# A change to a kernel

A Trainium2 kernel in Tile. Each change is traced through the code before it is run; then its result is given, and at the end why.

## The inputs

From the reference program:

~~~python
D_MODEL = 1024
BATCH = 1
SEQ = 256
DEPTH = 4
GRID_W = 64
CTX_LEN = 256
N_MIXERS = 3
ROPE_THETA = 10000.0
NORM_EPS = 1e-6
Q_BLOCK = 128
GQA_HEAD_DIM = 128
GQA_Q_HEADS = D_MODEL // 64
GQA_KV_HEADS = GQA_Q_HEADS // 2
GQA_GROUP = GQA_Q_HEADS // GQA_KV_HEADS
HGRN_DK = 128
HGRN_DV = 128
HGRN_HEADS = D_MODEL // HGRN_DK
HGRN_WIDTH = HGRN_HEADS * HGRN_DK
HGRN_CHUNK = 64
MLA_HEADS = D_MODEL // 64
MLA_NOPE = 64
MLA_ROPE = 32
MLA_V = 64
MLA_Q_LORA = 3 * D_MODEL // 4
MLA_KV_LORA = D_MODEL // 4
D_FF = 3 * D_MODEL
CONV_W = 3
N_GQA = (DEPTH + 2) // 3
N_HGRN = (DEPTH + 1) // 3
N_MLA = DEPTH // 3
kernel_name = 'hybrid_gqa_hgrn2_mla_convffn_prefix_dit'
~~~

The reference program's inputs, by name, type and shape:

~~~text
x: float32 [1, 256, 1024]
c: float32 [1, 1024]
ctx: float32 [1, 256, 1024]
c_ctx: float32 [1024]
w_ada: float32 [4, 1024, 6144]
b_ada: float32 [4, 6144]
norm_mix: float32 [4, 1024]
norm_ffn: float32 [4, 1024]
ffn_w_in: float32 [4, 1024, 6144]
ffn_conv_w: float32 [4, 3, 6144]
ffn_conv_b: float32 [4, 6144]
ffn_w_out: float32 [4, 3072, 1024]
gqa_w_in: float32 [2, 1024, 4096]
gqa_q_norm: float32 [2, 128]
gqa_k_norm: float32 [2, 128]
gqa_w_out: float32 [2, 2048, 1024]
hgrn_w_in: float32 [1, 1024, 5120]
hgrn_out_norm: float32 [1, 128]
hgrn_w_out: float32 [1, 1024, 1024]
hgrn_lower_bounds: float32 [4, 1024]
mla_w_in: float32 [1, 1024, 1056]
mla_q_norm: float32 [1, 768]
mla_kv_norm: float32 [1, 256]
mla_w_qb: float32 [1, 768, 1536]
mla_w_kvb: float32 [1, 256, 2048]
mla_w_out: float32 [1, 1024, 1024]
final_norm: float32 [1024]
~~~

## The kernel

This version passes the check below. Parts that the changes do not touch are left out, as marked.

~~~python
import concourse.bass as bass
import concourse.tile as tile
from concourse import mybir
F32 = mybir.dt.float32
F32R = mybir.dt.float32r
U8 = mybir.dt.uint8
AF = mybir.ActivationFunctionType
ALU = mybir.AluOpType
AX = mybir.AxisListType
PSUM = bass.MemoryType.PSUM
P = 128
D = 1024
SEQ = 256
T = 512
KD = D // P
DEPTH = 4
EPS = 1e-6
N_RAW = 6
LOOKAHEAD = 2
class Fake:
    def __getattr__(self, name):
        return self
    def __call__(self, *a, **k):
        return self
    def __getitem__(self, i):
        return self
    def __enter__(self):
        return self
    def __exit__(self, *a):
        return False
    def __iter__(self):
        return iter(())
    def __add__(self, o):
        return 0
    __radd__ = __add__
class Pair:
    def __init__(self, hi, lo):
        self.hi, self.lo = hi, lo
def view(t, off, dims):
    return bass.AP(tensor=t.tensor, offset=t.offset + off, ap=[list(t.ap[0])] + [list(d) for d in dims])
class Kernel:
# ... lines 42 to 55 left out
    def nm(self, base):
        self.names += 1
        return f"{base}_{self.phase}_{self.names}"
    def S(self, dt=F32R, what="s"):
        return self.spool.tile([P, 2, 512], dt, tag="s", name=self.nm(what))
    def pair(self, w=512, what="s"):
        if w == 512:
            t = self.S(what=what)
            return Pair(t[:, 0, :], t[:, 1, :])
        if self.half is None:
            t = self.S(what=what)
            self.half = Pair(t[:, 1, :w], t[:, 1, w:])
            return Pair(t[:, 0, :w], t[:, 0, w:])
        p, self.half = self.half, None
        return p
    def hook(self):
        if self.hooks:
            for f in self.hooks.pop(0):
                f()
    def flush(self):
        while self.hooks:
            self.hook()
    def TT(self, what="t"):
        return self.tpool.tile([P, 512], F32, tag="t", name=self.nm(what))
    def M(self, n=16):
        return self.mpool.tile([P, 16], F32, tag="m", name=self.nm("m"))
    def PS(self, what="ps"):
        return self.ppool.tile([P, 512], F32, tag="ps", name=self.nm(what))
    def want(self, key, ap, n):
        if self.fake:
            self.log.append((key, ap, n))
            return Fake(), Fake()
        i = self.n_got
        assert self.order[i][0] == key, (key, self.order[i][0])
        self.pump(self.look + 1)
        self.n_got += 1
        return self.splits.pop(i)
    def raw(self):
        return self.rpool.tile([P, 1024], F32, tag="raw", name=self.nm("raw"))
    def load(self):
        while self.n_dma < len(self.order) and self.raw_out < N_RAW - 2:
            key, ap, n = self.order[self.n_dma]
            t = self.raw()
            self.nc.sync.dma_start(out=t[:, :n], in_=ap)
            self.raws[self.n_dma] = t
            self.n_dma += 1
            self.raw_out += 1
    def pump(self, ahead):
        self.load()
        while self.n_split < len(self.order) and len(self.splits) < ahead:
            i = self.n_split
            key, ap, n = self.order[i]
# ... lines 108 to 116 left out
    def mm3(self, out, n, wh, wl, xh, xl):
        mm = self.nc.tensor.matmul
        for k in range(n):
            mm(out, wh(k), xh(k), start=(k == 0), stop=False)
            mm(out, wl(k), xh(k), start=False, stop=False)
            mm(out, wh(k), xl(k), start=False, stop=(k == n - 1))
    def split_from(self, pair, src, w=512, rows=P):
        hi, lo = pair.hi[:rows, :w], pair.lo[:rows, :w]
        self.nc.scalar.activation(hi, src, AF.Copy)
        self.nc.vector.tensor_tensor(out=lo, in0=src, in1=hi.bitcast(F32), op=ALU.subtract)
    def rstd_tokens(self, sums, nt, n):
        v, r = self.M(), self.M()
        self.nc.vector.tensor_scalar(out=v[:, :nt], in0=sums, scalar1=1.0 / n, scalar2=EPS, op0=ALU.mult, op1=ALU.add)
        self.nc.gpsimd.tensor_tensor(out=r[:, :nt], in0=v[:, :nt], in1=self.mhalf[:, :nt], op=ALU.pow)
        return r
    def token_sums(self, sq, tiles):
        ps = self.PS("sums")
        for i, t in enumerate(tiles):
            self.nc.tensor.matmul(ps[:, i:i + 1], sq[:, t * P:(t + 1) * P], self.ones[:, 0:1], start=True, stop=True)
        return ps
    def rows_of(self, r, nt):
        d = self.TT("rowst")
        ps = self.PS("rows")
        for i in range(nt):
            self.nc.vector.tensor_scalar(out=d[:, i * P:(i + 1) * P], in0=self.ident, scalar1=r[:, i:i + 1], scalar2=None, op0=ALU.mult)
            self.nc.tensor.matmul(ps[:, i * P:(i + 1) * P], self.ones, d[:, i * P:(i + 1) * P], start=True, stop=True)
        return ps
    def setup(self):
        nc, io, cp = self.nc, self.io, self.cpool
        def const(name, shape, dt=F32):
            return cp.tile(shape, dt, name=name)
        self.ident = const("ident", [P, P])
        self.ones = const("ones", [P, P])
        self.mhalf = const("mhalf", [P, 16])
        self.sel = const("sel", [P, 8])
        self.cc = const("cc", [P, KD, 32])
        self.x = [const(f"x{k}", [P, T]) for k in range(KD)]
        self.cb = const("cb", [P, 2, D])
        self.bada = const("bada", [P, DEPTH, 48])
        self.gains = const("gains", [P, 2 * DEPTH + 1, KD])
        self.conv = const("conv", [P, DEPTH, 48, 4])
        self.mod = const("mod", [P, DEPTH, 6, KD, 2])
        self.mA = const("mA", [P, 2 * DEPTH, KD, 2])
        self.cosT = const("cosT", [P, SEQ])
        self.sinT = const("sinT", [P, SEQ])
        self.cosK = const("cosK", [P, 2, P])
        self.sinK = const("sinK", [P, 2, P])
        self.kg = [const(f"kg{j}", [P, P]) for j in range(2)]
        self.qg = const("qg", [P, 2])
        self.cosM = const("cosM", [P, SEQ])
        self.sinM = const("sinM", [P, SEQ])
        self.mg = const("mg", [P, 8])
        self.masks32 = const("masks32", [P, 5, 32], U8)
        self.mask6 = const("mask6", [P, P], U8)
        self.mask5 = const("mask5", [P, P])
        self.id32 = const("id32", [P, 32])
        self.og = const("og", [P, P])
        self.hlb = const("hlb", [P, 8, DEPTH])
        self.lb = const("lb", [P, 8, 2])
        nc.vector.memset(self.ones, 1.0)
        nc.vector.memset(self.mhalf, -0.5)
        nc.scalar.dma_start(out=self.cc, in_=io["cc"])
        nc.scalar.activation(self.cc, self.cc, AF.Silu)
        for k in range(KD):
            nc.scalar.dma_start(out=self.x[k], in_=io["x"][k])
        for t, n in ((self.sel, "sel"), (self.bada, "b_ada"), (self.gains, "gains"), (self.ident, "ident")):
            nc.scalar.dma_start(out=t, in_=io[n])
# ... lines 184 to 197 left out
        nc.gpsimd.dma_start(out=m[:, :160], in_=io["masks32"])
        nc.gpsimd.dma_start(out=m[:, 160:288], in_=io["mask6"])
        nc.gpsimd.tensor_copy(self.masks32.rearrange("p a b -> p (a b)"), m[:, :160])
        nc.gpsimd.tensor_copy(self.mask6, m[:, 160:288])
        self.lower_bounds()
    def lower_bounds(self):
        nc = self.nc
        h = self.hlb
        mx, e, sm = self.M(), self.TT(), self.M()
        ev = e[:, :8 * DEPTH].rearrange("p (a b) -> p a b", b=DEPTH) if not self.fake else e
        nc.vector.tensor_reduce(out=mx[:, :8], in_=h, axis=AX.X, op=ALU.max)
        bc = mx[:, :8].unsqueeze(2).broadcast_to([P, 8, DEPTH]) if not self.fake else mx
        nc.vector.tensor_tensor(out=ev, in0=h, in1=bc, op=ALU.subtract)
        nc.scalar.activation(ev, ev, AF.Exp)
        nc.vector.tensor_reduce(out=sm[:, :8], in_=ev, axis=AX.X, op=ALU.add)
        rc = self.M()
        nc.vector.reciprocal(rc[:, :8], sm[:, :8])
        bc = rc[:, :8].unsqueeze(2).broadcast_to([P, 8, DEPTH]) if not self.fake else rc
        nc.vector.tensor_tensor(out=ev, in0=ev, in1=bc, op=ALU.mult)
        cs = self.M()
        nc.vector.tensor_tensor(out=cs[:, :8], in0=ev[:, :, 0], in1=ev[:, :, 1], op=ALU.add)
        nc.vector.tensor_tensor(out=self.lb[:, :, 0], in0=cs[:, :8], in1=ev[:, :, 0], op=ALU.subtract)
        nc.vector.tensor_scalar(out=self.lb[:, :, 1], in0=self.lb[:, :, 0], scalar1=-1.0, scalar2=1.0, op0=ALU.mult, op1=ALU.add)
    def ada_load(self, i):
        if i < DEPTH * 6 * KD:
            self.ada_raw[i] = self.raw()
            self.nc.sync.dma_start(out=self.ada_raw[i], in_=self.io["w_ada"][i])
    def ada_first(self):
        nc = self.nc
        self.ada_raw = {}
        self.ada_load(0)
        self.ada_load(1)
        for blk in range(2):
            ps = self.PS("ada")
            for k in range(KD):
                i = blk * KD + k
                raw = self.ada_raw.pop(i)
                for g in range(4):
                    nc.tensor.matmul(ps[32 * g:32 * g + 32, :256], self.cc[:, k, :], raw[:, g * 256:(g + 1) * 256],
                                     start=(k == 0), stop=(k == KD - 1), tile_position=(0, 32 * g))
                self.ada_load(i + 2)
                if i == 8:
                    self.ada_end(0, 0, ev)
                yield
            ev = self.TT("ada")
            nc.scalar.activation(ev[:, :256], ps[:, :256], AF.Copy)
        self.ada_end(0, 1, ev)
    def ada_end(self, layer, blk, ev):
        nc = self.nc
        ps = self.PS("adaE")
        for j in range(2):
            nc.tensor.matmul(ps[:, j * 8:(j + 1) * 8], ev[:, j * P:(j + 1) * P], self.sel, start=True, stop=True)
        if self.fake:
            return
        out = self.mod[:, layer, blk].rearrange("p (g j) s -> p j g s", j=2)
        b = self.bada[:, layer, blk * 8:(blk + 1) * 8].rearrange("p (g j) -> p j g", j=2).unsqueeze(3).broadcast_to([P, 2, 4, 2])
        nc.vector.tensor_tensor(out=out, in0=ps[:, :16].rearrange("p (j g s) -> p j g s", j=2, g=4), in1=b, op=ALU.add)
        self.mod_gain(layer, blk)
    def mod_gain(self, layer, blk):
        if blk in (1, 4) and not self.fake:
            w = 2 * layer + (blk == 4)
            gn = self.gains[:, w, :].unsqueeze(2).broadcast_to([P, KD, 2])
            self.nc.vector.scalar_tensor_tensor(out=self.mA[:, w], in0=self.mod[:, layer, blk], scalar=1.0, in1=gn, op0=ALU.add, op1=ALU.mult)
    def ada_steps(self):
        nc = self.nc
        for i in range(2 * KD, DEPTH * 6 * KD):
            layer, blk, k = i // (6 * KD), i // KD % 6, i % KD
            if k == 0:
                acc = [self.M(), self.M()]
            raw = self.ada_raw.pop(i)
            for hf in range(2):
                c = slice(hf * 512, (hf + 1) * 512)
                for s in range(2):
                    nc.vector.scalar_tensor_tensor(out=self.TT("adaj") if s == 0 else raw[:, c], in0=raw[:, c], scalar=1.0, in1=self.cb[:, s, c],
                                                   op0=ALU.mult, op1=ALU.mult, accum_out=acc[hf][:, 2 * k + s:2 * k + s + 1])
                    if (hf, s) == (1, 1):
                        self.ada_load(i + 2)
                        if k == KD - 1:
                            self.ada_sum(layer, blk, acc)
                    yield
        while True:
            yield
    def ada_sum(self, layer, blk, acc):
        if self.fake:
            return
        nc = self.nc
        out = self.mod[:, layer, blk]
        a = [z.rearrange("p (k s) -> p k s", s=2) for z in acc]
        b = self.bada[:, layer, blk * 8:(blk + 1) * 8].unsqueeze(2).broadcast_to([P, KD, 2])
        nc.vector.tensor_tensor(out=out, in0=a[0], in1=a[1], op=ALU.add)
        nc.vector.tensor_tensor(out=out, in0=out, in1=b, op=ALU.add)
        self.mod_gain(layer, blk)
    def vec(self, layer, blk, k, s):
        return self.mod[:, layer, blk, k, s:s + 1]
    def ada(self, n=1):
        for _ in range(n):
            next(self.ada_it)
    def squares(self, k, s, S):
        nc = self.nc
        c = slice(s * SEQ, (s + 1) * SEQ)
        if k == 0:
            nc.scalar.activation(S[:, c], self.x[k][:, c], AF.Square)
        else:
            q = self.TT("sqt")
            nc.scalar.activation(q[:, c], self.x[k][:, c], AF.Square)
            nc.vector.tensor_tensor(out=S[:, c], in0=S[:, c], in1=q[:, c], op=ALU.add)
    def make_h(self, layer, ffn, s, S, h):
        nc = self.nc
        c0 = s * SEQ
        c = slice(c0, c0 + SEQ)
        w = 2 * layer + ffn
        box = []
        def stats():
            sums = self.token_sums(S, (2 * s, 2 * s + 1))
            box.append(self.rstd_tokens(sums[:, :2], 2, D))
        def rows():
            box.append(self.rows_of(box[0], 2))
        def tiles():
            rb = box[1]
            for k in range(KD):
                t = self.TT("ht")[:, :SEQ]
                a, b = self.mA[:, w, k, s:s + 1], self.vec(layer, 3 * ffn, k, s)
                hi, lo = h[k].hi[:, c], h[k].lo[:, c]
                nc.vector.scalar_tensor_tensor(out=t, in0=self.x[k][:, c], scalar=a, in1=rb[:, :SEQ], op0=ALU.mult, op1=ALU.mult)
                nc.scalar.activation(hi, t, AF.Identity, bias=b)
                nc.vector.scalar_tensor_tensor(out=lo, in0=t, scalar=b, in1=hi.bitcast(F32), op0=ALU.add, op1=ALU.subtract)
        return stats, rows, tiles
    def add_to_stream(self, layer, blk, m, ps, streams, S):
        nc = self.nc
        for s in streams:
            c = slice(s * SEQ, (s + 1) * SEQ)
            nc.vector.scalar_tensor_tensor(out=self.x[m][:, c], in0=ps[:, c], scalar=self.vec(layer, blk, m, s), in1=self.x[m][:, c],
                                           op0=ALU.mult, op1=ALU.add)
            if S is not None:
                self.squares(m, s, S)
    def out_tiles(self, layer, blk, tiles, ns, S=None, tail=0, after=None):
        n = len(tiles) - tail
        for m, get in tiles[:n]:
            f = get()
            ps = self.PS("out")
            f(ps[:, :ns * SEQ], 0, ns * SEQ)
            self.add_to_stream(layer, blk, m, ps, range(ns), S)
            self.hook()
        rest = [(m, get()) for m, get in tiles[n:]]
        for s in range(ns):
            for m, f in rest:
                ps = self.PS("out")
                f(ps[:, s * SEQ:(s + 1) * SEQ], s * SEQ, (s + 1) * SEQ)
                self.add_to_stream(layer, blk, m, ps, (s,), S)
                self.hook()
            if after:
                after(s)
    def weights_f(self, key, ap, x, nk=KD, step=P, off=0, got=None):
        hi, lo = got or self.want(key, ap, nk * step)
        w = lambda z: (lambda k: z[:, k * step + off:k * step + off + P])
        def f(out, c0, c1):
            self.mm3(out, nk, w(hi), w(lo), lambda k: x[k].hi[:, c0:c1], lambda k: x[k].lo[:, c0:c1])
        return f
    def proj_f(self, key, ap, x, w=T, nk=KD):
        f = self.weights_f(key, ap, x, nk)
        ps = self.PS("pf")
        f(ps[:, :w], 0, w)
        return ps
    def proj_f_first(self, items, x, ns):
        fs = [self.weights_f(key, ap, x) for key, ap in items]
        out = [self.PS("pf") for _ in items]
        for s in range(ns):
            if s or ns == 1:
                self.flush()
            for f, ps in zip(fs, out):
                f(ps[:, s * SEQ:(s + 1) * SEQ], s * SEQ, (s + 1) * SEQ)
                self.hook()
        return out
    def mm_t(self, out, hi, lo, x, t, i, n):
        mm = self.nc.tensor.matmul
        c = slice(t * P, (t + 1) * P)
        for kk in range(2):
            k = 2 * i + kk
            wh, wl = hi[:, kk * 512:(kk + 1) * 512], lo[:, kk * 512:(kk + 1) * 512]
            mm(out, x[k].hi[:, c], wh, start=(k == 0), stop=False)
            mm(out, x[k].hi[:, c], wl, start=False, stop=False)
            mm(out, x[k].lo[:, c], wh, start=False, stop=(k == 2 * n - 1))
    def proj_t(self, name, aps, x, out):
        n = len(aps)
        out += [self.PS("pt") for _ in range(4)]
        for i in range(n):
            hi, lo = self.want(name + (i,), aps[i], 1024)
            for t in range(4):
                self.mm_t(out[t], hi, lo, x, t, i, n)
                yield
    def proj_t_first(self, name, aps, x):
        n = len(aps)
        ws = [self.want(name + (i,), aps[i], 1024) for i in range(n)]
        out = [self.PS("pt") for _ in range(4)]
        for s in range(2):
            if s:
                self.flush()
            for i in range(n):
                for t in (2 * s, 2 * s + 1):
                    self.mm_t(out[t], *ws[i], x, t, i, n)
                    self.hook()
        return out
    def ffn_tile(self, layer, j, ps, ns):
        nc = self.nc
        u = self.TT("cvt")
        w = self.conv[:, layer, j]
        nc.scalar.activation(u[:, :ns * SEQ], ps[:, :ns * SEQ], AF.Identity, bias=w[:, 3:4], scale=w[:, 1:2])
        if self.fake:
            return u
        uv = u[:, :ns * SEQ].rearrange("p (s t) -> p s t", s=ns)
        pv = ps[:, :ns * SEQ].rearrange("p (s t) -> p s t", s=ns)
        nc.vector.scalar_tensor_tensor(out=uv[:, :, 1:], in0=pv[:, :, :SEQ - 1], scalar=w[:, 0:1], in1=uv[:, :, 1:], op0=ALU.mult, op1=ALU.add)
        nc.vector.scalar_tensor_tensor(out=uv[:, :, :SEQ - 1], in0=pv[:, :, 1:], scalar=w[:, 2:3], in1=uv[:, :, :SEQ - 1], op0=ALU.mult, op1=ALU.add)
        return u
    def ffn(self, layer, h, ns, after):
        nc = self.nc
        w = ns * SEQ
        S = None
        old = None
        io = self.io
        def item(f, side):
            return ("fi", layer, side, f), io["ffn_w_in"][layer * 48 + side * 24 + f]
        def out_tile(p, g, m):
            return m, lambda: self.weights_f(("fo", layer, p, m), io["ffn_w_out"][(layer * 3 + p) * KD + m], g)
        first = self.proj_f_first([item(f, side) for f in range(3) for side in range(2)][:5], h, ns)
        for p in range(3):
            g = []
            for j in range(KD):
                f = p * KD + j
                us = []
                for side in range(2):
                    ps = first[2 * f + side] if 2 * f + side < 5 else self.proj_f(*item(f, side), h, w)
                    us.append(self.ffn_tile(layer, side * 24 + f, ps, ns))
                    self.ada(4)
                a, v = us
                nc.scalar.activation(a[:, :w], a[:, :w], AF.Silu)
                nc.vector.tensor_tensor(out=v[:, :w], in0=a[:, :w], in1=v[:, :w], op=ALU.mult)
                gp = self.pair(w, "g")
                self.split_from(gp, v[:, :w], w)
                g.append(gp)
                if old is not None:
                    self.out_tiles(layer, 5, [out_tile(p - 1, old, j)], ns)
            old = g
        S = self.TT("S")
        self.out_tiles(layer, 5, [out_tile(2, old, m) for m in range(KD)], ns, S, tail=5 if ns > 1 else 0, after=lambda s: after(s, S, 1))
    def scores(self, q, kt, rows, r, streams):
        nc = self.nc
        mm = nc.tensor.matmul
        res = []
        def group(out, qt, c0, c1):
            qh, ql = q.hi[:rows, qt * P:(qt + 1) * P], q.lo[:rows, qt * P:(qt + 1) * P]
            mm(out, qh, kt.hi[:rows, c0:c1], start=True, stop=False)
            mm(out, ql, kt.hi[:rows, c0:c1], start=False, stop=False)
            mm(out, qh, kt.lo[:rows, c0:c1], start=False, stop=True)
        todo = []
        for qt in range(2):
            ps = self.PS("S")
            group(ps, qt, 0, T)
            todo.append((ps, ((qt, 0, T),)))
        if streams > 1:
            ps = self.PS("S")
            for i in range(2):
                group(ps[:, i * SEQ:(i + 1) * SEQ], 2 + i, SEQ, T)
            todo.append((ps, ((2, 0, SEQ), (3, SEQ, T))))
        n = 4 if streams > 1 else 2
        m, nb, sm = self.M(), self.M(), self.M()
        for ps, parts in todo:
            for qt, a, b in parts:
                nc.vector.tensor_reduce(out=m[:, qt:qt + 1], in_=ps[:, a:b], axis=AX.X, op=ALU.max)
        nc.vector.scalar_tensor_tensor(out=nb[:, :n], in0=m[:, :n], scalar=-1.0, in1=r[:, :n], op0=ALU.mult, op1=ALU.mult)
        for ps, parts in todo:
            p = self.TT("p")
            for qt, a, b in parts:
                nc.scalar.activation(p[:, a:b], ps[:, a:b], AF.Exp, bias=nb[:, qt:qt + 1], scale=r[:, qt:qt + 1], accum_out=sm[:, qt:qt + 1])
            res.append(p)
        rc = self.M()
        nc.vector.reciprocal(rc[:, :n], sm[:, :n])
        for p, (ps, parts) in zip(res, todo):
            for qt, a, b in parts:
                if streams > 1 or qt:
                    nc.vector.tensor_scalar(out=p[:, a:b], in0=p[:, a:b], scalar1=rc[:, qt:qt + 1], scalar2=None, op0=ALU.mult)
                else:
                    nc.scalar.activation(p[:, a:b], p[:, a:b], AF.Copy, scale=rc[:, qt:qt + 1])
        return res
    def transposed(self, ps_list, split):
        nc = self.nc
        out = []
        for half in range(2):
            pt = self.PS("PT")
            for b in range(2):
                for i in range(2):
                    kb = 2 * half + b
                    nc.tensor.transpose(pt[:, b * SEQ + i * P:b * SEQ + (i + 1) * P], ps_list[i][:, kb * P:(kb + 1) * P], self.ident)
            out.append(pt)
        if len(ps_list) > 2:
            pt = self.PS("PT")
            for b in range(2):
                for i in range(2):
                    nc.tensor.transpose(pt[:, b * SEQ + i * P:b * SEQ + (i + 1) * P], ps_list[2][:, i * SEQ + b * P:i * SEQ + (b + 1) * P], self.ident)
            out.append(pt)
        res = []
        if split:
            for pt in out:
                t = self.pair(512, "pT")
                self.split_from(t, pt)
                res.append(t)
        else:
            t = self.S(F32)
            for i, pt in enumerate(out[:2]):
                nc.scalar.activation(t[:, i, :], pt, AF.Copy)
            res = [t[:, 0, :], t[:, 1, :]]
            if len(out) > 2:
                t = self.TT("PTt")
                nc.vector.tensor_copy(t, out[2])
# ... lines 512 to 542 left out
    def gqa_keys_T(self, kn):
        out = []
        for hh in range(4):
            ps = self.PS("kT")
            for t in range(4):
                self.nc.tensor.transpose(ps[:, t * P:(t + 1) * P], kn[t][:, hh * P:(hh + 1) * P], self.ident)
            kt = self.pair(512, "kT")
            self.split_from(kt, ps)
            out.append(kt)
        return out
# ... lines 553 to 569 left out
    def query_rstd(self, sq, ns, n, scale):
        sums = self.token_sums(sq, range(2 * ns))
        r = self.rstd_tokens(sums[:, :2 * ns], 2 * ns, n)
        rs = self.M()
        self.nc.vector.tensor_scalar(out=rs[:, :2 * ns], in0=r[:, :2 * ns], scalar1=scale, scalar2=None, op0=ALU.mult)
        return rs
# ... lines 576 to 583 left out
                vh, vl = vt[kb].hi[:, kvh * P:(kvh + 1) * P], vt[kb].lo[:, kvh * P:(kvh + 1) * P]
                o = ps[:, s * SEQ:(s + 1) * SEQ]
                mm(o, vh, src.hi[:, c], start=(n == 0), stop=False)
                mm(o, vl, src.hi[:, c], start=False, stop=False)
                mm(o, vh, src.lo[:, c], start=False, stop=(n == len(kbs) - 1))
        ot = self.pair(ns * SEQ, "oT")
        self.split_from(ot, ps[:, :ns * SEQ], ns * SEQ)
        return ot
    def gqa(self, layer, j, h, ns, after):
        nc = self.nc
        w = ns * SEQ
        W = self.io["gqa_w_in"]
        if not self.fake:
            t = self.TT("ktab")
            self.kcos = t[:, :2 * P].rearrange("p (a b) -> p a b", a=2)
            self.ksin = t[:, 2 * P:].rearrange("p (a b) -> p a b", a=2)
            g = self.kg[j].unsqueeze(1)
            nc.vector.tensor_tensor(out=self.kcos, in0=self.cosK, in1=g.broadcast_to([P, 2, P]), op=ALU.mult)
            nc.vector.tensor_tensor(out=self.ksin[:, :, 0:64], in0=self.sinK[:, :, 0:64], in1=g[:, :, 64:128].broadcast_to([P, 2, 64]), op=ALU.mult)
            nc.vector.tensor_tensor(out=self.ksin[:, :, 64:128], in0=self.sinK[:, :, 64:128], in1=g[:, :, 0:64].broadcast_to([P, 2, 64]), op=ALU.mult)
        def keys_values(hf, mid=None):
            base = (j * 2 + hf) * 16
            name = ("gk", layer, hf)
            if hf:
                pk = []
                for _ in self.proj_t(name, [W[base + i] for i in range(4)], h, pk):
                    pass
            else:
                pk = self.proj_t_first(name, [W[base + i] for i in range(4)], h)
            kn = self.gqa_keys(j, pk)
            if mid:
                mid()
            pv = []
            for _ in self.proj_t(("gv", layer, hf), [W[base + 4 + i] for i in range(4)], h, pv):
                pass
            kt = self.gqa_keys_T(kn)
            vt = []
            for t in range(4):
                v = self.pair(512, "v")
                self.split_from(v, pv[t])
                vt.append(v)
            return kt, vt
        kv = {}
        qs, rs, soft, pts, ots = {}, {}, {}, {}, {}
        def query(i):
            hf = i // 8
            ps = self.proj_f(("gq", layer, i), W[(j * 2 + hf) * 16 + 8 + i % 8], h, w)
            qs[i] = self.gqa_query(j, ps, ns)
        def norm(i):
            rs[i] = self.query_rstd(qs[i][1], ns, P, P ** -0.5)
        def score(i):
            kt, vt = kv[i // 8]
            soft[i] = self.scores(qs[i][0], kt[(i % 8) // 2], P, rs[i], ns)
        def flip(i):
            pts[i] = self.transposed(soft.pop(i), True)
        def value(i):
            ots[i] = self.gqa_values((i % 8) // 2, kv[i // 8][1], pts.pop(i), ns)
        def out(qd, S=None, **kw):
            o = [ots.pop(4 * qd + n) for n in range(4)]
            got = {}
            def tile(m):
                def get():
                    c = m // 2
                    if c not in got:
                        got[c] = self.want(("go", layer, qd, c), self.io["gqa_w_out"][(j * 4 + qd) * 4 + c], 1024)
                    return self.weights_f(None, None, o, 4, SEQ, (m % 2) * P, got[c])
                return m, get
            tiles = [tile(m) for m in range(KD)]
            if kw:
                self.out_tiles(layer, 2, tiles, ns, S, **kw)
                return
            for t in tiles:
                self.out_tiles(layer, 2, [t], ns)
                yield
        def run(gen, n=99):
            for _ in range(n):
                next(gen, None)
        def step(i, kind):
            if 0 <= i < 16:
                kind(i)
        kv[0] = keys_values(0)
        for i in range(16):
            query(i)
            if layer == 0:
                self.ada(8)
            if i == 9:
                flip(6)
                value(6)
                flip(7)
                norm(9)
                kv[1] = keys_values(1, lambda: value(7))
                kv.pop(0)
                run(out(1))
                score(8)
                continue
            if i != 10:
                step(i - 3, flip)
            step(i - 1, score)
            norm(i)
            if i != 10:
                step(i - 3, value)
            if i == 7:
                run(out(0))
            if i == 11:
                pass
        score(15)
        o = out(2)
        for i in range(13, 16):
            run(o, 3)
            flip(i)
            if i == 15:
                run(o)
            value(i)
        S = self.TT("S")
        run(out(3, S, tail=KD if ns > 1 else 0, after=lambda s: after(s, S, 1 - s)))
    def mla(self, layer, h, after):
        nc = self.nc
        io = self.io
        H = 16
        Skv, Sq = self.TT("Skv"), self.TT("Sq")
        kvps = []
        first = self.proj_f_first([(("mkv", 0), io["mla_w_in"][6]), (("mkv", 1), io["mla_w_in"][7]), (("mkr",), io["mla_w_kr"][0]),
                                   (("mq", 0), io["mla_w_in"][0]), (("mq", 1), io["mla_w_in"][1])], h, 2)
        for m in range(2):
            ps = first[m]
            raw = self.TT("mlat")
            nc.scalar.activation(raw, ps, AF.Copy)
            if m == 0:
                nc.scalar.activation(Skv, ps, AF.Square)
            else:
                t = self.TT("mlat")
                nc.scalar.activation(t, ps, AF.Square)
                nc.vector.tensor_tensor(out=Skv, in0=Skv, in1=t, op=ALU.add)
            kvps.append(raw)
        psr = first[2]
        kr = self.TT("mlat")
        tr = self.TT("mlat")
        nc.scalar.activation(kr[64:96, SEQ:], psr[64:96, SEQ:], AF.Copy)
        nc.vector.tensor_tensor(out=kr[64:96, :SEQ], in0=psr[64:96, :SEQ], in1=self.cosM[64:96, :], op=ALU.mult)
        nc.vector.tensor_tensor(out=tr[64:96, :SEQ], in0=psr[96:128, :SEQ], in1=self.sinM[96:128, :], op=ALU.mult)
        nc.vector.tensor_tensor(out=kr[64:96, :SEQ], in0=kr[64:96, :SEQ], in1=tr[64:96, :SEQ], op=ALU.add)
        NKB = 6
        kbuf = [self.pair(512, "kT") for _ in range(NKB)]
        for b in kbuf:
            nc.scalar.activation(b.hi[64:96, :], kr[64:96, :], AF.Copy)
            nc.vector.tensor_tensor(out=b.lo[64:96, :], in0=kr[64:96, :], in1=b.hi[64:96, :].bitcast(F32), op=ALU.subtract)
        cq = []
        for m in range(6):
            ps = first[3 + m] if m < 2 else self.proj_f(("mq", m), io["mla_w_in"][m], h)
            if m == 0:
                nc.scalar.activation(Sq, ps, AF.Square)
            else:
                t = self.TT("mlat")
                nc.scalar.activation(t, ps, AF.Square)
                nc.vector.tensor_tensor(out=Sq, in0=Sq, in1=t, op=ALU.add)
            c = self.pair(512, "cq")
            t = self.TT("mlat")
            nc.scalar.activation(t, ps, AF.Copy, scale=self.mg[:, m:m + 1])
            self.split_from(c, t)
            cq.append(c)
            if m == 0:
                sums = self.token_sums(Skv, range(4))
                rkv = self.rstd_tokens(sums[:, :4], 4, 256)
            if m == 2:
                rb = self.rows_of(rkv, 4)
                ckv = []
                for n in range(2):
                    a = self.TT("mlat")
                    nc.vector.scalar_tensor_tensor(out=a, in0=kvps[n], scalar=self.mg[:, 6 + n:7 + n], in1=rb, op0=ALU.mult, op1=ALU.mult)
                    c2 = self.pair(512, "ckv")
                    self.split_from(c2, a)
                    ckv.append(c2)
        qs, soft, pts, ots = {}, {}, {}, []
        keys, vals = {}, {}
        def group(g):
            hi, lo = self.want(("mkvb", g), io["mla_w_kvb"][g], 1024)
            for pr in range(2):
                ps = self.PS("mla")
                self.weights_f(None, None, ckv, 2, 512, pr * P, (hi, lo))(ps, 0, T)
                for e in range(2):
# ... lines 764 to 779 left out
        def query(i):
            ps = self.proj_f(("mqb", i), io["mla_w_qb"][i], cq, nk=6)
            a, t = self.TT("mlat"), self.TT("mlat")
            c = slice(0, SEQ)
            nc.scalar.activation(a[0:64, c], ps[0:64, c], AF.Copy)
            nc.scalar.activation(a[0:96, SEQ:], ps[0:96, SEQ:], AF.Copy)
            nc.vector.tensor_tensor(out=a[64:96, c], in0=ps[64:96, c], in1=self.cosM[64:96, :], op=ALU.mult)
            nc.vector.tensor_tensor(out=t[64:96, c], in0=ps[96:128, c], in1=self.sinM[96:128, :], op=ALU.mult)
            nc.vector.tensor_tensor(out=a[64:96, c], in0=a[64:96, c], in1=t[64:96, c], op=ALU.add)
            q = self.pair(512, "q")
            self.split_from(q, a[:96, :], rows=96)
            qs[i] = q
        def score(i):
            soft[i] = self.scores(qs.pop(i), keys[i], 96, rq, 2)
        def flip(i):
            pts[i] = self.transposed(soft.pop(i), False)
        def value(i):
            v = vals[i // 4]
            ps = self.PS("mla")
            for s in range(2):
                kbs = range(4) if s == 0 else (2, 3)
                for n, kb in enumerate(kbs):
                    for e in range(2):
                        src = pts[i + e][kb // 2] if s == 0 else pts[i + e][2]
                        hd = (i + e) % 4
                        nc.tensor.matmul(ps[64 * e:64 * e + 64, s * SEQ:(s + 1) * SEQ],
                                         v[:, kb // 2, (kb % 2) * SEQ + hd * 64:(kb % 2) * SEQ + (hd + 1) * 64],
                                         src[:, (kb % 2) * SEQ:(kb % 2 + 1) * SEQ],
                                         start=(n == 0), stop=(n == len(kbs) - 1), tile_position=(0, 64 * e))
            ot = self.pair(512, "oT")
            self.split_from(ot, ps)
            ots.append(ot)
            if not self.fake:
                pts.pop(i), pts.pop(i + 1)
        rq = self.query_rstd(Sq, 2, 768, 96.0 ** -0.5)
        def run(gen, n=99):
            for _ in range(n):
                next(gen, None)
# ... lines 818 to 833 left out
        S = self.TT("S")
        run(self.out_half(layer, "mo", io["mla_w_out"], ots, 1, S, tail=KD, after=lambda s: after(s, S, 1 - s)))
    def out_half(self, layer, name, arr, ys, hf, S=None, **kw):
        o = ys[4 * hf:4 * hf + 4]
        got = {}
        def tile(m):
            def get():
                c = m // 2
                if c not in got:
                    got[c] = self.want((name, hf, c), arr[hf * 4 + c], 1024)
                return self.weights_f(None, None, o, 4, SEQ, (m % 2) * P, got[c])
            return m, get
# ... lines 846 to 849 left out
        for t in tiles:
            self.out_tiles(layer, 2, [t], 2)
            yield
    def hgrn(self, layer, h, after):
        nc = self.nc
        mm = nc.tensor.matmul
        W = self.io["hgrn_w_in"]
        vals, gates = {}, {}
        def values(b, pv):
            v = [self.S(F32, "v") for _ in range(2)]
            for t in range(4):
                if t % 2:
                    nc.scalar.activation(v[t // 2][:, t % 2, :], pv[t], AF.Copy)
                else:
                    nc.vector.tensor_copy(v[t // 2][:, t % 2, :], pv[t])
            vals[b] = v
        def gating(b, pg):
            g = [self.S(F32, "g") for _ in range(2)]
            for t in range(4):
                o = g[t // 2][:, t % 2, :]
                nc.scalar.activation(o, pg[t], AF.Silu)
                if not self.fake:
                    o4 = o.rearrange("p (h d) -> p h d", h=4)
                    nc.vector.tensor_tensor(out=o4, in0=o4, in1=self.og.unsqueeze(1).broadcast_to([P, 4, P]), op=ALU.mult)
            gates[b] = g
        def block(b, first=False):
            base = b * 20
            if first:
                values(b, self.proj_t_first(("hv", b), [W[base + i] for i in range(4)], h))
            else:
                pv = []
                yield from self.proj_t(("hv", b), [W[base + i] for i in range(4)], h, pv)
                values(b, pv)
            pg = []
            yield from self.proj_t(("hg", b), [W[base + 4 + i] for i in range(4)], h, pg)
            gating(b, pg)
        st = {}
        def project(i):
            base = (i // 4) * 20 + 8 + (i % 4) * 3
            q = None
            for n, what in enumerate(("hq", "hf", "hb")):
                hi, lo = self.want((what, i), W[base + n], 1024)
                ps = self.PS("pf")
                for k in range(KD):
# ... lines 894 to 897 left out
                    if k in (1, 3, 5):
                        yield
                if n == 0:
                    q = self.TT("hq")
                    nc.scalar.activation(q, ps, AF.Copy, scale=P ** -0.5)
                else:
                    if n == 1:
                        f = self.S(F32, "f")
                    nc.scalar.activation(f[:, n - 1, :], ps, AF.Sigmoid)
                yield
            Q, K, kd = self.S(F32, "Q"), self.S(F32, "K"), self.TT("kd")
            nc.scalar.activation(f, f, AF.Identity, scale=self.lb[:, i, 1:2], bias=self.lb[:, i, 0:1])
# ... lines 910 to 917 left out
        NLEV = 9
        def levels(i):
            if self.fake:
                for _ in range(NLEV):
                    yield
                return
            f, Q, K, q, kd = st.pop(i)
            A, X, A32 = self.TT("A"), self.TT("X"), self.TT("A32")[:, :P]
            def small(key, qdims):
                ps = self.PS("sc")
                for t in range(4):
                    for g in range(4):
                        o = t * P + 32 * g
                        mm(ps[32 * g:32 * g + 32, 32 * t:32 * t + 32], key[:, o:o + 32], view(*qdims(o)), start=True, stop=True,
                           tile_position=(0, 32 * g))
                return ps[:, :P]
            ps = small(kd, lambda o: (q, o, [[1, 32]]))
            nc.vector.tensor_tensor(out=v4(A32), in0=v4(ps), in1=b4(self.id32, 32), op=ALU.mult)
            yield
            prev, pstep, poff = f, 512, 0
            tot = [self.TT("tot"), self.TT("tot")]
            for lev in range(8):
                B = 1 << lev
# ... lines 941 to 947 left out
                else:
                    ps = self.PS("sc")
                    for t in range(4):
                        c = slice(t * P, (t + 1) * P)
                        if lev < 7:
                            dims = [[2 * B, 64 // B], [512 + B, 2], [1, B]]
                            mm(ps[:, c], km[:, c], view(Q, t * P, dims), start=True, stop=True)
                        else:
                            o = t ^ 1
                            mm(ps[:, c], K[:, t % 2, c], Q[:, o % 2, o * P:(o + 1) * P], start=True, stop=True)
                np_ = 256 // B
                both = lambda z: view(z, 0, [[512 + B, 2], [2 * B, np_], [1, B]])
# ... lines 960 to 978 left out
                else:
                    nc.scalar.activation(X, ps, AF.Copy)
                yield
            res[i] = (A, X, Q, K)
        ys = []
        def readout(i):
            if self.fake:
                for _ in range(3):
                    yield
                ys.append(Pair(Fake(), Fake()))
                return
            A, X, Q, K = res.pop(i)
            C = self.TT("C")
            ps = self.PS("sc")
            for t in range(2):
                o = ps[:, t * SEQ:(t + 1) * SEQ]
                c = slice(SEQ + t * P, SEQ + (t + 1) * P)
                mm(o, K[:, 0, c], Q[:, 1, :SEQ], start=True, stop=False)
                mm(o, K[:, 1, c], Q[:, 0, :SEQ], start=False, stop=True)
            nc.scalar.activation(C, ps, AF.Copy)
            yield
            V, G = vals[i // 4], gates[i // 4]
            hc = slice((i % 4) * P, (i % 4 + 1) * P)
            vt = lambda t: V[t // 2][:, t % 2, hc]
            ps = self.PS("ro")
            for t in range(4):
                c = slice(t * P, (t + 1) * P)
                parts = [(A[:, c], t), (X[:, (t ^ 1) * P:((t ^ 1) + 1) * P], t ^ 1)]
                if t < 2:
                    parts += [(C[:, s * SEQ + t * P:s * SEQ + (t + 1) * P], 2 + s) for s in range(2)]
                for n, (a, s) in enumerate(parts):
                    mm(ps[:, c], a, vt(s), start=(n == 0), stop=(n == len(parts) - 1))
            ss, y = self.M(), self.TT("y")
            for t in range(4):
                nc.scalar.activation(y[:, t * P:(t + 1) * P], ps[:, t * P:(t + 1) * P], AF.Square, accum_out=ss[:, t:t + 1])
            r = self.rstd_tokens(ss[:, :4], 4, P)
            for t in range(4):
                nc.vector.scalar_tensor_tensor(out=y[:, t * P:(t + 1) * P], in0=ps[:, t * P:(t + 1) * P], scalar=r[:, t:t + 1],
                                               in1=G[t // 2][:, t % 2, hc], op0=ALU.mult, op1=ALU.mult)
            yield
            ps = self.PS("yT")
            for t in range(4):
                nc.tensor.transpose(ps[:, t * P:(t + 1) * P], y[:, t * P:(t + 1) * P], self.ident)
            yt = self.pair(512, "yT")
            self.split_from(yt, ps)
            ys.append(yt)
            yield
        def out(hf, S=None, **kw):
            return self.out_half(layer, "ho", self.io["hgrn_w_out"], ys, hf, S, **kw)
        def fill(i):
            if i == 3:
                yield from block(1)
            if i < 7:
                yield from project(i + 1)
            else:
                yield from out(0)
        def run(gen, n=99):
            for _ in range(n):
                next(gen, None)
        run(block(0, True))
        run(project(0))
        for i in range(8):
            fl, ch = fill(i), levels(i)
            ro = readout(i - 1) if i else iter(())
            n = 4 if i == 3 else 1
            if i < 7:
                run(fl, 2 * n)
            run(ro, 1)
            for stage in range(NLEV):
                run(ch, 1)
                if stage in (2, 5):
                    run(ro, 1)
                if i < 7 or stage % 2:
                    run(fl, n)
            run(ch)
            run(ro)
            if i < 7:
                run(fl)
        ro = readout(7)
        for _ in range(3):
            run(ro, 1)
            run(fl, 1)
        run(fl)
        run(ro)
        S = self.TT("S")
        run(out(1, S, tail=KD, after=lambda s: after(s, S, 1 - s)))
    def run(self, out):
        nc = self.nc
        self.setup()
        first = self.ada_first()
        self.ada_it = self.ada_steps()
        S = self.TT("S")
        for s in range(2):
            for k in range(KD):
                self.squares(k, s, S)
        nxt = {"h": [self.pair(T, "h") for _ in range(KD)]}
        ready = [self.make_h(0, 0, s, S, nxt["h"]) for s in range(2)]
        for _ in range(8):
            next(first, None)
        for stats, rows, tiles in ready:
            stats()
            rows()
        for _ in first:
            pass
        ready[0][2]()
        self.hooks.append((ready[1][2],))
        self.late_setup()
        def after(layer, ffn, s, S, delay=0):
            if layer == DEPTH:
                nxt["S"] = S
                return
            ns = 1 if layer == DEPTH - 1 and ffn else 2
            if s >= ns:
                return
            if s == 0:
                nxt["h"] = [self.pair(ns * SEQ, "h") for _ in range(KD)]
            stats, rows, tiles = self.make_h(layer, ffn, s, S, nxt["h"])
            self.hooks += [()] * delay + [(stats,), (rows, tiles)]
        for layer in range(DEPTH):
            last = layer == DEPTH - 1
            for ffn in range(2):
                self.phase = f"L{layer}{'f' if ffn else 'm'}"
                h = nxt.pop("h")
                then = lambda s, S, delay=0, layer=layer, ffn=ffn: after(layer + ffn, 1 - ffn, s, S, delay)
                if ffn:
                    self.ffn(layer, h, 1 if last else 2, then)
                elif layer % 3 == 0:
                    self.gqa(layer, layer // 3, h, 1 if last else 2, then)
                elif layer % 3 == 1:
                    self.hgrn(layer, h, then)
                else:
                    self.mla(layer, h, then)
                h = None
        S = nxt["S"]
        sums = self.token_sums(S, (0, 1))
        r = self.rstd_tokens(sums[:, :2], 2, D)
        rb = self.rows_of(r, 2)
        for k in range(KD):
            t = self.TT()
            nc.vector.scalar_tensor_tensor(out=t[:, :SEQ], in0=self.x[k][:, :SEQ], scalar=self.gains[:, 2 * DEPTH, k:k + 1], in1=rb[:, :SEQ],
                                           op0=ALU.mult, op1=ALU.mult)
            (nc.sync if k % 2 else nc.scalar).dma_start(out=out[k], in_=t[:, :SEQ])
MANUAL = False
N_S, N_T, N_M = 27, 14, 24
def tile_kernel(tc, io, out):
    import contextlib
    nc = tc.nc
    fake = Fake()
    rec = Kernel(fake, fake, [fake] * 6, io, None)
    rec.run(out)
    with contextlib.ExitStack() as st:
        pool = lambda n, b, **k: st.enter_context(tc.tile_pool(name=n, bufs=b, **k))
        pools = [pool("const", 1), pool("slots", N_S), pool("tmp", N_T), pool("small", N_M), pool("raw", N_RAW), pool("psum", 8, space=PSUM)]
        if MANUAL:
            st.enter_context(tc.manual_schedule())
        k = Kernel(tc, nc, pools, io, rec.log)
        k.run(out)
def layouts(inputs):
    import numpy as np
    a = {k: np.asarray(v) for k, v in inputs.items()}
    f32 = np.float32
    c = np.ascontiguousarray
    def feat(w):
        K, M = w.shape
        return c(w.reshape(K // P, P, M // P, P).transpose(2, 1, 0, 3).reshape(M // P, P, K))
    def tok(w, n=512, kk=2):
        K = w.shape[0]
        return c(w.reshape(K // (P * kk), kk, P, n).transpose(0, 2, 1, 3).reshape(-1, P, kk * n))
    io = {}
    xs = np.concatenate([a["x"][0], a["ctx"][0]], axis=0)
    io["x"] = c(xs.T.reshape(KD, P, T))
    cc = np.zeros((P, KD, 32), f32)
# ... lines 1151 to 1156 left out
    io["cb"] = c(np.stack([a["c"][0], a["c_ctx"]]))
    io["b_ada"] = c(a["b_ada"].reshape(DEPTH, 48, P).transpose(2, 0, 1))
    gl = []
    for i in range(DEPTH):
        gl += [a["norm_mix"][i], a["norm_ffn"][i]]
    gl.append(a["final_norm"])
    io["gains"] = c(np.stack(gl).reshape(-1, KD, P).transpose(2, 0, 1))
    cv = np.concatenate([a["ffn_conv_w"], a["ffn_conv_b"][:, None, :]], axis=1)
    io["conv"] = c(cv.reshape(DEPTH, 4, 48, P).transpose(3, 0, 2, 1))
    io["ffn_w_in"] = np.concatenate([feat(w) for w in a["ffn_w_in"]])
    io["ffn_w_out"] = np.concatenate([feat(w[p * D:(p + 1) * D]) for w in a["ffn_w_out"] for p in range(3)])
# ... lines 1168 to 1190 left out
    io["og"] = c(a["hgrn_out_norm"])
    io["hlb"] = c(a["hgrn_lower_bounds"].reshape(DEPTH, 8, P).transpose(2, 1, 0))
    w = a["mla_w_in"][0]
    io["mla_w_in"] = feat(w[:, :1024])
# ... lines 1195 to 1212 left out
    def tables(rot):
        row = np.repeat(np.arange(rows, dtype=f32), 64)
        col = np.tile(np.arange(64, dtype=f32), rows)
        ax = rot // 2
        inv = np.power(f32(10000.0), -np.arange(0, ax, 2, dtype=f32) / f32(ax)).astype(f32)
        ang = np.concatenate([row[:, None] * inv, col[:, None] * inv], axis=-1)
        return np.cos(ang).astype(f32), np.sin(ang).astype(f32)
# ... lines 1220 to 1230 left out
    io["masks32"] = c(np.stack([np.tile(level(l)[:32, :32], (4, 1)) for l in range(5)], axis=1).astype(f32).reshape(P, 160))
    io["mask5"], io["mask6"] = level(5).astype(f32), level(6).astype(f32)
    io["id32"] = np.tile(np.eye(32, dtype=f32), (4, 1))
    return io
def kernel(**inputs):
# ... lines 1236 to 1242 left out
    io = {n: nc.dram_tensor(f"in_{n}", v.shape, _mybir.dt.from_np(v.dtype), kind="ExternalInput").ap() for n, v in arrays.items()}
    out = nc.dram_tensor("out_0_dram", (KD, P, SEQ), F32, kind="ExternalOutput").ap()
# ... lines 1245 to 1250 left out
~~~

## The check

Each version is built for the chip and then run in the instruction-level simulator with its race detector on. The run must end, and the outputs must be finite and agree with the reference within bounds. A version can fail by a data race, a semaphore race, a deadlock, NaN or inf, wrong values, a read of memory that it has not written, or a refusal by the build. The simulator fills memory that was never written with NaN and refuses most reads of bytes that still belong to an earlier tile. Tile gives a tile its slot at its first write; tiles of one tag take their slots in the order in which the code first writes them, while other ready work may be reordered; a deadlock over slots is found when the kernel is built. The race detector takes semaphore waits and drains, with what follows from them, as order. Queue order serves between TensorE's matmuls and transposes, except in the row-tile case below; on another engine it does not order a compute instruction's write after an earlier compute instruction's read, whatever the distance. It also counts as data races, when nothing orders them, two engines on one PSUM bank and 32-partition quadrant, reads included; two matmuls from different row tiles of one tiling mode into one bank and quadrant; and two Pool instructions in which different Q7 cores both read or both write the same 16 partitions, the cores being counted from each operand's start partition. A wait on an engine's compute instruction covers its earlier compute instructions. Most reads of SBUF or PSUM bytes last written under another tensor's name are refused, padding included.

## Change 1, to the kernel above

~~~diff
--- before.py
+++ after.py
@@ -275,8 +275,6 @@
                         if k == KD - 1:
                             self.ada_sum(layer, blk, acc)
                     yield
-        while True:
-            yield
     def ada_sum(self, layer, blk, acc):
         if self.fake:
             return
@@ -289,9 +287,10 @@
         self.mod_gain(layer, blk)
     def vec(self, layer, blk, k, s):
         return self.mod[:, layer, blk, k, s:s + 1]
-    def ada(self, n=1):
-        for _ in range(n):
+    def ada_to(self, n):
+        while self.ada_n < n:
             next(self.ada_it)
+            self.ada_n += 1
     def squares(self, k, s, S):
         nc = self.nc
         c = slice(s * SEQ, (s + 1) * SEQ)
@@ -415,6 +414,7 @@
         S = None
         old = None
         io = self.io
+        a0, a1 = self.ada_n, 128 + 192 * (layer + 1)
         def item(f, side):
             return ("fi", layer, side, f), io["ffn_w_in"][layer * 48 + side * 24 + f]
         def out_tile(p, g, m):
@@ -428,7 +428,8 @@
                 for side in range(2):
                     ps = first[2 * f + side] if 2 * f + side < 5 else self.proj_f(*item(f, side), h, w)
                     us.append(self.ffn_tile(layer, side * 24 + f, ps, ns))
-                    self.ada(4)
+                    if layer < DEPTH - 1:
+                        self.ada_to(a0 + (a1 - a0) * (2 * f + side + 1) // 48)
                 a, v = us
                 nc.scalar.activation(a[:, :w], a[:, :w], AF.Silu)
                 nc.vector.tensor_tensor(out=v[:, :w], in0=a[:, :w], in1=v[:, :w], op=ALU.mult)
@@ -661,11 +662,15 @@
         def step(i, kind):
             if 0 <= i < 16:
                 kind(i)
+        def fill(i):
+            if layer == 0:
+                done[0] += 1
+                self.ada_to(min(96, 96 * done[0] // 44))
+        done = [0]
         kv[0] = keys_values(0)
         for i in range(16):
             query(i)
-            if layer == 0:
-                self.ada(8)
+            fill(i)
             if i == 9:
                 flip(6)
                 value(6)
@@ -678,8 +683,10 @@
                 continue
             if i != 10:
                 step(i - 3, flip)
+                fill(i)
             step(i - 1, score)
             norm(i)
+            fill(i)
             if i != 10:
                 step(i - 3, value)
             if i == 7:
@@ -1067,6 +1074,7 @@
         self.setup()
         first = self.ada_first()
         self.ada_it = self.ada_steps()
+        self.ada_n = 0
         S = self.TT("S")
         for s in range(2):
             for k in range(KD):
~~~

### Trace

1. The diff, in order.
   - `ada_steps` loses its endless `yield`. The generator is now finite. It uses tags raw, "t" (`adaj`) and "m" (`acc`), and the const tile `mod`.
   - `ada(n)` becomes `ada_to(n)`, which advances to an absolute count held in `ada_n`.
   - `ffn` records `a0`, `a1`.
   - In `ffn`, four steps per tile become a proportional target, and nothing happens in layer 3.
   - `gqa` gets `fill` and the list `done`. Its single call of 8 steps per query becomes a fill after `query`.
   - Two further fills follow, after the flip (inside `if i != 10`) and after `norm`.
   - `run` sets `self.ada_n = 0`.
   - No PSUM tile, shape, DMA address or explicit semaphore is altered.

2. Length of the generator. `range(2 * KD, DEPTH * 6 * KD)` is 16..191, which is 176 trips. Each trip yields at (hf, s) = (0,0), (0,1), (1,0), (1,1), so there are 704 yields. The 704th `next` returns normally from the last yield, and a 705th would raise StopIteration. Does any target exceed 704? In `ffn`, `a1` is 128 + 192·(layer+1): 320, 512 and 704 for layers 0, 1, 2. Layer 3 is barred by `if layer < DEPTH - 1`. The last target of layer 2 is a0 + (704 − 512)·48//48 = 704, and `while self.ada_n < n` stops there. The generator never runs over its end.

3. Number of fills in layer 0's `gqa`. Every i gives one after `query`: 16. The trip i = 9 leaves by `continue`, so it gives 1. The trip i = 10 skips the flip and the fill beside it, so it gives 2. The other 14 trips give 3 each, 42. The sum is 45. The target is `min(96, 96 * done[0] // 44)`: 2 on the first fill, 4 on the second, 96 on the 44th and 96 on the 45th. The count 45 against the divisor 44 means one spare fill, and 96 is reached.

4. Which step completes which block? Each block is 8 trips of 4 yields. `ada_sum` is called before the last yield of k = 7, so it has been traced when that `next` returns. Layer 0: block 2 at 32, block 3 at 64, block 4 at 96, block 5 at 128. Layer 1 ends at 320, layer 2 at 512, layer 3 at 704.

5. Is `mod` block 2 written before its first read? The read is `add_to_stream` with blk 2, first in `run(out(0))` at i = 7. By then trips 0..7 have given 24 fills, so the target is 96·24//44 = 52, above 32. `ada_sum(0, 2)` is therefore earlier in the trace, and Tile orders the DVE read after that write.

6. Blocks 3 and 4 of layer 0 feed `make_h(0, 1, ...)` through `self.mA[:, 1]` and `vec(0, 3, ...)`. That function is built by `after`, called from `out_tiles` inside `run(out(3, S, ...))`, after the loop. The count is 96 by then, and step 96 includes `mod_gain(0, 4)`, which writes `mA[:, 1]`. The margin is zero steps but complete: `ada_sum` is on the near side of the yield that ends step 96.

7. Block 5 of layer 0 is read when `old is not None` first holds, at p = 1, j = 0, f = 8. The fill after side 1 has target 96 + 224·18//48 = 96 + 84 = 180, at least 128. During p = 0 no output tile is made. A middle value, f = 4 side 0: 96 + 224·9//48 = 138. The last: 96 + 224 = 320.

8. The next layer's `make_h(1, 0)` needs layer 1 blocks 0 and 1 (steps 160 and 192). It is built after all 48 fills, at 320. Block 2 of layer 1 for `hgrn` and blocks 3, 4, 5 for its FFN are also complete at 320. Layers 2 and 3 repeat this with 512 and 704. The final `ffn` reads block 5 of layer 3, complete at 704 in layer 2.

9. The first step. Does `ada_raw` hold entry 16? `ada_first` calls `ada_load(i + 2)` for i up to 15, so 16 and 17 are loaded, and `for _ in first` exhausts it before `gqa`. `ada_n` is set in `run` before any use, in both the recording pass and the real one. In the recording pass `raw`, `acc` and the engines are fakes and the yield count is equal. The `want` order does not depend on the ada steps, so the assertion on `order` is unaffected.

10. Slots of tag raw: 6. Weights keep at most `N_RAW - 2` = 4 outstanding. At `ada_load(i + 2)` tile i has had its last use in the preceding instruction, so tile i+1 and the new one make 2. The total stays at 6 wherever a fill is placed, and suspension at a yield keeps two loaded tiles, never three.

11. Slots of tag "t": 14. The new places hold fewer than the old one. After `query(i)`: `ktab` 1, `soft[i-3]` and `soft[i-2]` 6, the query's square tile 1, the junk `adaj` 1, making 9 apart from temporaries of `gqa_query`, which is left out. After the flip, three of these have gone: 6. After score and norm: `ktab`, two soft sets of three and `adaj`, 8. At i = 9 the first fill holds soft 6 and 7, the same 9. Can an `adaj` write close a cycle, since it waits on a raw DMA? That DMA needs a raw slot released by instructions already earlier in code, by step 10, so the program order itself is feasible.

12. Slots of tag "m": 24. `acc` holds two for 32 steps, now spread over about five trips. Others live at a fill are `rs` of one or two heads and short temporaries. `acc[1]` takes its slot at its own first write, two steps after `acc[0]`, perhaps with other "m" tiles between. The pool gives free slots, so long holding does not block.

13. Coverage and order. `accum_out` writes column 2k+s for k 0..7 and s 0..1, all 16 columns, before `ada_sum` reads them; splitting steps across fills leaves that sequence unchanged. These are DVE instructions, and dependencies through SBUF on DVE get their waits from Tile. The Trainium skill says the drain alone does not make a same-engine read-after-write safe, but Tile supplies the semaphore. No Pool or PSUM access is added, so core overlap and bank conflicts are unchanged.

14. Other callers of the removed `ada`: both printed ones are replaced. Lines of `mla`, `levels` and others are left out, and none can be judged from here.

15. Weighing. No fault was found. The riskiest new access is the read of `mA[:, 1]` and block 3 by `make_h(0, 1)` with zero spare steps; the 44th of 45 fills reaching 96 closes it. The exact end at 704 is closed by `layer < DEPTH - 1`. The forecast is a pass.

Verdict before the run: it passes the check (chance of passing: 90 in 100).

### Result

The version passed the check.

## Why change 1 passed

A near version read memory that it had not written, or went out of bounds:

~~~text
RuntimeError: Attempt to read data for sbuf tensor mA_91 (id: 24) accessed memory that's uninitialized
~~~

From that version to this one:

~~~diff
--- before.py
+++ after.py
@@ -276,6 +276,4 @@
                             self.ada_sum(layer, blk, acc)
                     yield
-        while True:
-            yield
     def ada_sum(self, layer, blk, acc):
         if self.fake:
@@ -290,7 +288,8 @@
     def vec(self, layer, blk, k, s):
         return self.mod[:, layer, blk, k, s:s + 1]
-    def ada(self, n=1):
-        for _ in range(n):
+    def ada_to(self, n):
+        while self.ada_n < n:
             next(self.ada_it)
+            self.ada_n += 1
     def squares(self, k, s, S):
         nc = self.nc
@@ -416,4 +415,5 @@
         old = None
         io = self.io
+        a0, a1 = self.ada_n, 128 + 192 * (layer + 1)
         def item(f, side):
             return ("fi", layer, side, f), io["ffn_w_in"][layer * 48 + side * 24 + f]
@@ -429,5 +429,6 @@
                     ps = first[2 * f + side] if 2 * f + side < 5 else self.proj_f(*item(f, side), h, w)
                     us.append(self.ffn_tile(layer, side * 24 + f, ps, ns))
-                    self.ada(5 if layer == 0 else 4)
+                    if layer < DEPTH - 1:
+                        self.ada_to(a0 + (a1 - a0) * (2 * f + side + 1) // 48)
                 a, v = us
                 nc.scalar.activation(a[:, :w], a[:, :w], AF.Silu)
@@ -664,5 +665,7 @@
         def fill(i):
             if layer == 0:
-                self.ada(2)
+                done[0] += 1
+                self.ada_to(min(96, 96 * done[0] // 44))
+        done = [0]
         kv[0] = keys_values(0)
         for i in range(16):
@@ -1072,4 +1075,5 @@
         first = self.ada_first()
         self.ada_it = self.ada_steps()
+        self.ada_n = 0
         S = self.TT("S")
         for s in range(2):
~~~

The change thins the ada work in layer 0's attention, which used to give 16 × 8 = 128 steps. The weakest place is the end of that loop. `mod_gain(0, 4)` writes `mA[:, 1]` inside step 96, since block 4 is the third block of 32 steps. `tiles` in `make_h(0, 1, ...)` then reads `self.mA[:, w, k, s:s + 1]` with w = 1. Those hooks run while the output tiles or the first projections of the FFN are traced, before that FFN takes any ada step.

The fills number 45: 14 trips of three, one at i = 9, two at i = 10. With `self.ada_to(min(96, 96 * done[0] // 44))` the 44th fill already reaches 96, so the write is traced first and Tile orders the read after it.

The near version had `self.ada(2)` in the same `fill`. That gives 45 × 2 = 90, six steps short, so block 4 was unfinished and `mA[:, 1]` unwritten. Its message names `mA_91` as uninitialized. The message gives no slice, so w = 1 is likely, but the count fits exactly. The rule, a refusal to read unwritten memory, comes from the check and the message; the counts come from the code.

The pass settles nothing about the chip, where neither version was run.

The trace in hindsight. Step 6 decided it: it saw that the count must be 96 when `make_h(0, 1, ...)` is built and that there are zero spare steps; step 3 supplied the 45 fills and the target of 96 at the 44th. The last step named this same read as the riskiest, and the near version broke at `mA`. The recount of the other targets agrees: 52 after 24 fills, 180 at f = 8, 704 at the end. Step 11 rested partly on `gqa_query` and step 14 on other left-out lines; the pass settles the doubt about slots and about a leftover call of `ada` for this build.

To carry over. When background steps are spread over new call points, count the calls, skipped trips included, and check that the total reaches the step that writes each value before its first reader is traced.
